# A change to a kernel

A Trainium2 kernel in raw Bass. Each change is traced through the code before it is run; then its result is given, and at the end why.

## The inputs

From the reference program:

~~~python
D_MODEL = 1024
BATCH = 1
SEQ = 512
DEPTH = 1
DEC_BATCH = 8
DEC_SEQ = 4
PAST_LEN = 2048
PAGE_SIZE = 128
HEAD_DIM = 64
D_ATT = D_MODEL
N_ATT_HEADS = D_ATT // HEAD_DIM
D_SSM = D_MODEL
N_SSM_HEADS = D_SSM // HEAD_DIM
N_SSM_GROUPS = 2
D_STATE = 128
CONV_WIDTH = 4
CONV_DIM = D_SSM + 2 * N_SSM_GROUPS * D_STATE
SSD_CHUNK = 128
D_MIX = D_ATT + D_SSM
DILATED_CONFIGS = ((128, 1), (512, 4), (2048, 16))
MAX_WINDOW = 2048
ATT_BLOCK = 128
PEER_HEADS = 8
PEER_NKEYS = 128
PEER_EXPERTS = PEER_NKEYS * PEER_NKEYS
PEER_TOPK = 16
PEER_DKEY = 256
PEER_BLOCK = 128
LN_EPS = 1e-5
RMS_EPS = 1e-5
ALPHA = (2 * DEPTH) ** 0.25
BETA = (8 * DEPTH) ** -0.25
Q_OFF = 0
K_OFF = D_ATT
V_OFF = 2 * D_ATT
Z_OFF = 3 * D_ATT
XBC_OFF = Z_OFF + D_SSM
DT_OFF = XBC_OFF + CONV_DIM
N_IN = DT_OFF + N_SSM_HEADS
kernel_name = 'hybrid_ssd_dilated_peer_step'
~~~

The reference program's inputs, by name, type and shape:

~~~text
x_prompt: float32 [1, 512, 1024]
x_sample: float32 [8, 4, 1024]
cache_k: float32 [1, 8, 2048, 16, 64]
cache_v: float32 [1, 8, 2048, 16, 64]
state_conv: float32 [1, 8, 3, 1536]
state_ssm: float32 [1, 8, 16, 64, 128]
w_in: float32 [1, 1024, 5648]
conv_w: float32 [1, 1536, 4]
conv_b: float32 [1, 1536]
dt_bias: float32 [1, 16]
a_log: float32 [1, 16]
d_skip: float32 [1, 16]
ssm_norm_g: float32 [1, 1024]
w_out: float32 [1, 2048, 1024]
ln1_g: float32 [1, 1024]
ln1_b: float32 [1, 1024]
peer_wq: float32 [1, 1024, 2048]
peer_keys: float32 [1, 2, 128, 128]
peer_u: float32 [1, 16384, 1024]
peer_v: float32 [1, 16384, 1024]
ln2_g: float32 [1, 1024]
ln2_b: float32 [1, 1024]
~~~

## The kernel

This version passes the check below. Parts that the changes do not touch are left out, as marked.

~~~python
import math
from contextlib import ExitStack
import numpy as np
import concourse.bass as bass
from concourse import mybir
F32 = mybir.dt.float32
U32 = mybir.dt.uint32
F32R = mybir.dt.float32r
I32 = mybir.dt.int32
ALU = mybir.AluOpType
ACT = mybir.ActivationFunctionType
AX = mybir.AxisListType
P = 128
D = 1024
DC = D // P
# ... lines 16 to 20 left out
TILES = QT + 1
# ... lines 22 to 32 left out
PH, PK, TOPK = 8, 128, 16
# ... lines 34 to 37 left out
SLAB = 32
GRP = 4
DT = 3
DEN = DT * P
FOLD = P // NS
RING = 8
# ... lines 44 to 61 left out
def constants():
# ... lines 63 to 90 left out
    for name, a in cols.items():
        at[name] = (n, a.shape[1])
        parts.append(a)
# ... lines 94 to 99 left out
        self.sem, self.base, self.n = sem, 0, 0
# ... lines 101 to 112 left out
def layer(nc, t):
    ctx = ExitStack()
    with ctx:
        def sem(name):
            return ctx.enter_context(nc.semaphore(name))
        KW = 256
        overlays = []
        def overlay(at, *dims, kind=F32):
            n = len(overlays)
            with nc.sbuf_tensor(f"under{n}", [P, int(at * KW)], F32):
                with nc.sbuf_tensor(f"overlay{n}", [P, int(np.prod(dims))], kind) as tensor:
                    overlays.append((tensor, dims))
# ... lines 125 to 207 left out
        def copy_cache(sp, side, x):
            src, dst = (("cache_k", "o_ks"), ("cache_vall", "o_vsall"))[side]
            cutout = lambda ap, lo: ap.rearrange("b s d -> b (s d)")[:, bass.ds(x * CHUNK + lo, CHUNK)]\
# ... lines 211 to 215 left out
        def sp_project(sp):
# ... lines 217 to 221 left out
            with sp.Fori(0, BLOCKS // 4) as x:
# ... lines 223 to 232 left out
        def act_project(act):
# ... lines 234 to 242 left out
            with act.Fori(0, 4) as x:
# ... lines 244 to 246 left out
            with act.Fori(0, 4) as x:
# ... lines 248 to 251 left out
            with act.Fori(0, 3) as x:
                for s in range(4):
                    hi(x + 8, s, (rows_ready, x * 10 + (5 if s < 2 else 10)))
        def pool_project(pool):
# ... lines 256 to 262 left out
            with pool.Fori(0, BLOCKS // 4) as x:
                for s in range(4):
                    pool.wait_ge(w_hi, x * 4 + (s + 1))
                    pool.tensor_tensor(ws[1][:, s], wraw[:, s], ws[0][:, s].bitcast(F32), ALU.subtract).then_inc(w_lo, 1)
        def dve_split_x(dve):
            for c in range(DC):
                dve.wait_ge(x_hi, c + 1)
                dve.tensor_tensor(xs[1][:, c, 0:TOK], xraw[:, c], xs[0][:, c, 0:TOK].bitcast(F32), ALU.subtract).then_inc(x_lo, 1)
            dve.wait_ge(x_hi, DC + 1)
            dve.tensor_tensor(dtw[1], dtw_raw, dtw[0].bitcast(F32), ALU.subtract).then_inc(x_lo, 1)
        def pe_project(pe):
# ... lines 274 to 282 left out
            with pe.Fori(0, FT // 4) as x:
# ... lines 284 to 292 left out
            with pe.Fori(0, VG // 2) as x:
# ... lines 294 to 302 left out
        def dve_project(dve):
# ... lines 304 to 307 left out
            with dve.Fori(0, XF // 4) as x:
# ... lines 309 to 313 left out
            with dve.Fori(0, 4) as x:
# ... lines 315 to 320 left out
            with dve.Fori(0, VG // 2) as x:
# ... lines 322 to 325 left out
        after = {}
        def dve_dt(dve):
# ... lines 328 to 339 left out
            after["ratio"] = step(dve.tensor_scalar(ratio, tmpb, 1.0, 1e-30, ALU.subtract, ALU.max))
# ... lines 341 to 973 left out
        def dve_ssd_run(dve):
            dve.wait_ge(normg_in, 16)
            dve.wait_ge(consts_in, 96)
            def differ(i):
# ... lines 978 to 982 left out
                dve_ssd.count_done(i, "wdiff", dve.tensor_tensor(wend[0:r, i], bank[0:r, b0 + 3, H:2 * H], tmpa[0:r, i], ALU.subtract))
# ... lines 984 to 1108 left out
        def layer_norm(dve, n, i, dst, work, g, b, product, loaded):
# ... lines 1110 to 1125 left out
            step(dve.tensor_scalar(x, x, mv[0:r, s, 0:1], mv[0:r, s, 1:2], ALU.subtract, ALU.mult))
# ... lines 1127 to 1231 left out
                        mm = pe.matmul(bank[0:NS, 6 + half, :], const("fold"), fsb[:, half * 512:(half + 1) * 512], start=True, stop=True)
                    mm.then_inc(mixed, 1)
                mm = tile(3, c, use(32 + c))
                mm.then_inc(mixed, 1) if c == 15 else mm.then_inc(w_used, 1)
                if c == 7:
                    turn_h(pe, 2)
                if c == 13:
                    turn_h(pe, 3)
            turn_h(pe, 4)
        def turn_h(pe, n):
            i = ORDER[n]
            pe.wait_ge(ln_step.sem, lnm["out", n])
            if n:
                pe.wait_ge(h_lo, 2 * n)
            for c in range(DC):
                mm = pe.transpose(bank[:, 4 + c // 4, (c % 4) * P:(c % 4) * P + rows(i)], h1[0:rows(i), i, c * P:(c + 1) * P],
                                  ident[0:rows(i), 0:rows(i)])
                if c % 4 == 3:
                    mm.then_inc(h_turned, 1)
        def turned_h(i, k):
            return bank[:, 4 + k, :].rearrange("p (c n) -> p c n", n=P)[:, :, 0:rows(i)]
        def low_h(dve, n):
            i = ORDER[n]
            for k in range(2):
                dve.wait_ge(h_hi, 2 * n + k + 1)
                hi, lo = (x[:, 4 * k:4 * k + 4, i * P:i * P + rows(i)] for x in hh)
                dve.tensor_tensor(lo, turned_h(i, k), hi.bitcast(F32), ALU.subtract).then_inc(h_lo, 1)
        def dve_out(dve):
            dve.wait_ge(ln_in, 32)
            act_ssd.wait(dve, QT, "last_kept")
            for s in range(2):
                dve.wait_ge(hn_stored[s], 16 * (NB // 2))
            def norm(n):
                i = ORDER[n]
                def loaded():
                    dve.wait_ge(xres_in[n % 2], 16 * (n // 2 + 1))
                    dve.wait_ge(mixed, n + 1)
                    return xres[0:rows(i), n % 2]
                b0 = 6 if i == QT else 2 * (i % 2)
                layer_norm(dve, n, i, h1[0:rows(i), i], hpre, lng, lnb, bank[0:rows(i), b0:b0 + 2, :], loaded)
            norm(0)
            norm(1)
            low_h(dve, 0)
            low_h(dve, 1)
            norm(2)
            norm(3)
            low_h(dve, 2)
            low_h(dve, 3)
            norm(4)
            low_h(dve, 4)
        def act_out(act):
            for n, i in enumerate(ORDER):
                if n == 2:
                    act.wait_ge(w_used, 15 + 16)
                    act.copy(fsb.rearrange("p (b n) -> p b n", b=2), bank[:, 6:8, :]).then_inc(fold_in, 1)
                act_root(act, n, i)
                for k in range(2):
                    act.wait_ge(h_turned, 2 * n + k + 1)
                    act.copy(hh[0][:, 4 * k:4 * k + 4, i * P:i * P + rows(i)], turned_h(i, k)).then_inc(h_hi, 1)
            for g in range(1, FOLD):
                act.dma_start(h1[g * NS:(g + 1) * NS, QT], h1[0:NS, QT]).then_inc(h_folded, 16)
        h_folded = sem("h_folded")
        QF = 2 * PH
        qT, skT = cut(66, 2, TOK), cut(74, 2, P)
        uraw = [overlay(at, DC, P) for at in (75, 79, 159, 163)]
        us = overlay(84, 4, DC, P, kind=F32R), overlay(50, 4, DC, P, kind=F32R)
        u_in, u_hi, u_lo = [sem(f"u_in{s}") for s in range(4)], sem("u_hi"), sem("u_lo")
        sall = cut(10, TILES, QF, PK)
        skT_in = sem("skT_in")
        q_ready, q_kept, s_ready, s_kept = (sem(n) for n in ("q_ready", "q_kept", "s_ready", "s_kept"))
        sall_zeroed = sem("sall_zeroed")
        def sp_query(sp):
            sp.dma_start(skT, t["peer_keys"]).then_inc(skT_in, 16)
            for s in range(4):
                sp.dma_start(uraw[s], t["peer_wq"][s]).then_inc(u_in[s], 16)
            copy_cache(sp, 1, 4)
            with sp.Fori(1, QF // 4) as k:
                for s in range(4):
                    sp.wait_ge(u_lo, k * 4 + (s - 3))
                    sp.dma_start(uraw[s], t["peer_wq"][bass.ds(k * 4 + s, 1)].rearrange("f p c n -> p (f c) n")).then_inc(u_in[s], 16)
# ... lines 1312 to 1317 stand in the diff
            def lo(a, s):
                pool.wait_ge(u_hi, a + 1)
                pool.tensor_tensor(us[1][:, s], uraw[s], us[0][:, s].bitcast(F32), ALU.subtract).then_inc(u_lo, 1)
            with pool.Fori(0, (QF + 2 * AHEAD) // 4) as x:
                for s in range(4):
                    lo(x * 4 + s, s)
            pool.wait_ge(topk.sem, after["sparse"])
            def early_row(g):
                if g >= 4:
                    pool.wait_ge(erow_done, g - 3)
                pool.indirect_dma_start(ering[g % 4], None, t["peer_rows"], bass.IndirectOffsetOnAxis(ap=rows3[:, g:g + 1], axis=0))\
                    .then_inc(erow_in[g % 4], 16)
            for g in range(4):
                early_row(g)
            for n in range(DT * AHEAD):
                lo(QF + 2 * AHEAD + n, n % 4)
                if n >= 4 and n % 2 == 0 and n // 2 + 2 < EARLY_ROWS:
# ... lines 1335 to 1340 stand in the diff
            pe.wait_ge(ln_step.sem, lnm["out", QT])
            pe.sem_inc(s_ready, 2)
            def query(f, s):
                pe.wait_ge(u_lo, f + 1)
                pe.wait_ge(q_kept, f + 1)
                for half in range(2):
                    for c in range(DC):
                        mm = product(pe, bank[:, 2 * (s % 2) + half, 0:HALF], [w[:, s, c] for w in us],
                                     [h[:, c, half * HALF:(half + 1) * HALF] for h in hh], c == 0, c == DC - 1)
                mm.then_inc(q_ready, 1)
            def score(f, s):
                pe.wait_ge(q_kept, f + 3)
                pe.wait_ge(s_kept, f * 2 + 2)
                for i in range(TILES):
                    mm = pe.matmul(bank[0:rows(i), 4 + 2 * (s % 2) + i // QT, (i % QT) * P:(i % QT + 1) * P],
                                   qT[:, s % 2, i * P:i * P + rows(i)], skT[:, s % 2], start=True, stop=True)
                mm.then_inc(s_ready, 1)
            with pe.Fori(0, QF // 4) as k:
                for s in range(5):
                    if s < 4:
                        query(k * 4 + s, s)
                    if s:
                        score(k * 4 + (s - 1), s - 1)
        def act_query(act):
            act.sem_inc(q_kept, 2)
            act.wait_ge(mixed, TILES)
            for s in range(4):
                hi_of(act, s, 0)
            with act.Fori(0, QF // 4) as k:
                for s in range(4):
                    f = k * 4 + s
                    act.wait_ge(q_ready, f + 1)
                    act.wait_ge(s_ready, f + 1)
                    act.copy(qT[:, s % 2].rearrange("p (h n) -> p h n", h=2), bank[:, 2 * (s % 2):2 * (s % 2) + 2, 0:HALF]).then_inc(q_kept, 1)
                    hi_of(act, s, k + 1)
        def dve_query(dve):
            dve.sem_inc(s_kept, 4)
            dve.wait_ge(sall_zeroed, 1)
            with dve.Fori(0, QF // 4) as k:
                for s in range(4):
                    f = k * 4 + s
                    dve.wait_ge(s_ready, f + 3)
                    dve.tensor_copy(sall[:, 0:QT, bass.ds(f, 1)].rearrange("p i o n -> p i (o n)"),
                                    bank[:, 4 + 2 * (s % 2), :].rearrange("p (i n) -> p i n", n=P)).then_inc(s_kept, 1)
                    dve.tensor_copy(sall[0:NS, QT, bass.ds(f, 1)].rearrange("p o n -> p (o n)"), bank[0:NS, 5 + 2 * (s % 2), 0:P]).then_inc(s_kept, 1)
        K8 = 8
        sc, sv = cut(100, QF, PK), cut(108, QF, TOPK)
        su = cut(109, QF, TOPK).bitcast(U32)
        si = cut(110, QF, TOPK)
        FULL = TOPK // 2
        CAND = TOPK + (FULL - 1) * FULL + TOPK - FULL
        cand = cut(111, PH, CAND)
        cv, cu, ca = cut(119, PH, TOPK), cut(119.5, PH, TOPK).bitcast(U32), cut(120, PH, TOPK).bitcast(U32)
        caf = cut(120.5, 2, PH, TOPK)
        cb_ = cut(121.5, PH, TOPK).bitcast(U32)
        first_, last_, row_ = cut(114, PH, TOPK), cut(114.5, PH, TOPK), cut(115, PH, TOPK)
        hot = cut(122, PH, TOPK, TOPK)
        chosen = cut(130, 3, PH * TOPK)
        hsum, hrec = cut(131.5, PH), cut(131.6, PH)
        slotT = cut(133, 3, DEN)
        rows3, w3, gate3 = cut(138, SLOTS).bitcast(U32), cut(139, SLOTS), cut(138.5, SLOTS)
        rows4, gate4 = cut(140, SLOTS).bitcast(U32), cut(140.5, SLOTS)
        rowsS, gateS, wS = cut(139.5, SLOTS_S).bitcast(U32), cut(139.625, SLOTS_S), cut(139.75, SLOTS_S)
        PER_ROWS, APART = TOPK // 2, 14
        EARLY_ROWS = DT * PER_ROWS
        ering = [cut(34 + 4 * r, D) for r in range(4)]
        erow_in, erow_done, h_copied = [sem(f"erow_in{s}") for s in range(4)], sem("erow_done"), sem("h_copied")
        picked, gate_exp, ch_turned, ch_kept = sem("picked"), sem("gate_exp"), sem("ch_turned"), sem("ch_kept")
        topk = Steps(sem("topk"))
        PER_TILE = 1 + 5 * QF + 4 + 5 * PH + 11 + 2 * 3 + 3
        SPARSE_TILE = PER_TILE + 2
        cv2 = cut(132, PH, TOPK)
        def dve_topk(dve):
            step = topk
            dve.wait_ge(s_kept, 2 * QF + 4)
            NEGBIG = -3.0e38
            fences = []
            searched = [0]
            def between(row):
                searched[0] += 1
                if row and searched[0] % APART == 0 and searched[0] // APART <= PER_ROWS:
                    row(searched[0] // APART - 1)
            def fence():
                step.wait(dve)
                fences.append(0)
# ... lines 1426 to 1441 left out
            def tile(scores, exps, kept, row=None):
                searched[0] = 0
                step(dve.tensor_copy(sc, scores))
                step.wait(dve)
                top16(lambda f: sc[:, f], PK, lambda f, k: sv[:, f, K8 * k:K8 * k + K8], lambda f, k: su[:, f, K8 * k:K8 * k + K8], QF, row)
                step.wait(dve)
                step(dve.tensor_copy(si, su))
                v = sv.rearrange("p (h s) k -> p h s k", s=2)
                spread = lambda x, n: x.unsqueeze(3).to_broadcast([P, PH, x.shape[2], n])
                step(dve.tensor_tensor(cand[:, :, 0:TOPK], v[:, :, 0, 0:1].to_broadcast([P, PH, TOPK]), v[:, :, 1], ALU.add))
                step(dve.tensor_tensor(cand[:, :, TOPK:CAND - FULL].rearrange("p h (a b) -> p h a b", b=FULL), spread(v[:, :, 0, 1:FULL], FULL),
                                       v[:, :, 1, 0:FULL].unsqueeze(2).to_broadcast([P, PH, FULL - 1, FULL]), ALU.add))
                step(dve.tensor_tensor(cand[:, :, CAND - FULL:], v[:, :, 0, FULL:], v[:, :, 1, 0:1].to_broadcast([P, PH, FULL]), ALU.add))
                step.wait(dve)
                top16(lambda f: cand[:, f], CAND, lambda f, k: cv[:, f, K8 * k:K8 * k + K8],
                      lambda f, k: cu[:, f, K8 * k:K8 * k + K8], PH, row)
                step.wait(dve)
                step(dve.tensor_scalar(ca, cu, 3, None, ALU.logical_shift_right))
                step(dve.tensor_scalar(cb_, cu, 7, None, ALU.bitwise_and))
                step.wait(dve)
                step(dve.tensor_copy(caf[:, 0], ca))
                step(dve.tensor_copy(caf[:, 1], cb_))
                step.wait(dve)
                step(dve.scalar_tensor_tensor(last_, caf[:, 0], float(FULL + 1), caf[:, 1], ALU.is_equal, ALU.mult))
                step(dve.tensor_scalar(first_, caf[:, 0], 1.0, float(FULL), ALU.is_equal, ALU.mult))
                step(dve.tensor_scalar(row_, caf[:, 0], -1.0, 0.0, ALU.add, ALU.max))
                step.wait(dve)
                step(dve.tensor_tensor(caf[:, 0], row_, last_, ALU.add))
                step(dve.tensor_tensor(first_, first_, last_, ALU.subtract))
                step.wait(dve)
                step(dve.tensor_tensor(caf[:, 1], caf[:, 1], first_, ALU.add))
                step(dve.tensor_tensor(cv2, cv, cv[:, :, 0:1].to_broadcast([P, PH, TOPK]), ALU.subtract))
                shifted = step.n
                step.wait(dve)
                if kept is not None:
                    dve.wait_ge(ch_turned, kept)
                iv = si.rearrange("p (h s) k -> p h s k", s=2)
                for side in range(2):
                    step(dve.tensor_tensor(hot, caf[:, side].unsqueeze(3).to_broadcast([P, PH, TOPK, TOPK]),
                                           const("iota")[:, 0:TOPK].unsqueeze(1).unsqueeze(1).to_broadcast([P, PH, TOPK, TOPK]), ALU.is_equal))
                    step.wait(dve)
                    step(dve.tensor_tensor(hot, hot, iv[:, :, side].unsqueeze(2).to_broadcast([P, PH, TOPK, TOPK]), ALU.mult))
                    step.wait(dve)
                    step(dve.tensor_reduce(chosen[:, side].rearrange("p (h k) -> p h k", k=TOPK), hot, AX.X, ALU.add))
                    step.wait(dve)
                dve.wait_ge(gate_exp, exps)
                step(dve.tensor_reduce(hsum, cv2, AX.X, ALU.add))
                step.wait(dve)
                step(dve.reciprocal(hrec, hsum))
                step.wait(dve)
                step(dve.tensor_tensor(chosen[:, 2].rearrange("p (h k) -> p h k", k=TOPK), cv2,
                                       hrec.unsqueeze(2).to_broadcast([P, PH, TOPK]), ALU.mult))
                step.wait(dve)
                return shifted
            for s, (i, r, to, gates) in enumerate(((DT, P, rows3, gate3), (QT, NS, rows4, gate4))):
                shifted = tile(sall[:, i], s + 1, None)
                if s == 0:
                    after["shifted_sparse"] = shifted
                step(dve.scalar_tensor_tensor(to[0:r], chosen[0:r, 0], float(PK), chosen[0:r, 1], ALU.mult, ALU.add))
                step(dve.tensor_copy(gates[0:r], chosen[0:r, 2]))
                step.wait(dve)
            after["sparse"] = step.base + step.n
            dve.wait_ge(h_copied, 1)
            with dve.Fori(0, DT) as i:
                step.enter(i, PER_TILE)
                def early_dot(r):
                    at = ering[r % 4].rearrange("p (b n) -> p b n", b=2)
                    dve.wait_ge(erow_in[r % 4], i * (16 * PER_ROWS // 4) + 16 * (r // 4 + 1))
                    dve.scalar_tensor_tensor(at, at, 1.0, bank[:, 4:6, :], ALU.mult, ALU.mult, accum_out=w3[:, bass.ds(i * PER_ROWS + r, 1)]).then_inc(erow_done, 1)
                after["shifted"] = step.outer + tile(sall[:, bass.ds(i, 1)].rearrange("p o f n -> p (o f) n"), i + 3, i + 1, early_dot)
            step.leave(DT)
            after["topk"] = after["sparse"] + DT * PER_TILE
        AHEAD = 16
        EARLY, SLABS = AHEAD * TILES, DEN // SLAB
        UPS = 3
        TAIL = EARLY + SLABS * UPS
        ORDER_IN_SLAB = (("u", 0, 0), 0, ("u", 0, 1), 1, 2, ("u", 1, 0), 3, ("u", 1, 1), 4, 5, ("u", 2, 0), 6, ("u", 2, 1), 7)
        LEAD, KEEP_LAG = 2, 3
        slab = [cut(10, PK, SLAB), cut(26, PK, SLAB)]
        aring = cut(66, 4, DEN)
        hot_a, hot_b = cut(100, 2, 4, P), cut(104, 2, 4, P)
# ... lines 1523 to 1529 stand in the diff
        row_in = [sem(f"row_in{r}") for r in range(RING)]
        row_done = sem("row_done")
# ... lines 1532 to 1539 stand in the diff
            pool.wait_ge(folded, 16 * 2 * FOLD)
            pool.wait_ge(erow_done, EARLY_ROWS)
            tables = (t["peer_rows"], t["peer_v"].rearrange("a p n -> (a p) n"))
            def gather(g):
                table, j = tables[(g + EARLY_ROWS) // UROWS], (g + EARLY_ROWS) % UROWS
                at = rows3[:, j:j + 1] if j < SLOTS else rowsS[:, j - SLOTS:j - SLOTS + 1]
# ... lines 1546 to 1552 stand in the diff
                sp.sem_inc(a_stored[s], 16)
            for s in range(2):
                sp.sem_inc(slab_stored[s], 16)
            def fetch(a, s, free):
                sp.wait_ge(*free)
                sp.dma_start(uraw[s], t["peer_u"][bass.ds(a, 1)].rearrange("a p c n -> p (a c) n")).then_inc(u_in[s], 16)
            def keep(a, s, g):
                sp.wait_ge(gelu_done, a + 5)
                sp.dma_start(t["act"][bass.ds(g, 1), :, s].rearrange("g p n -> p (g n)"), aring[:, s]).then_inc(a_stored[s], 16)
            for s in range(4):
                fetch(s, s, (u_lo, s + (QF - 3)))
            with sp.Fori(0, EARLY // 4) as x:
                for s in range(4):
                    fetch(x * 4 + (s + 4), s, (u_lo, x * 4 + (s + QF + 1)))
                    keep(x * 4 + s, s, x)
            def keep_slab(n):
                sp.wait_ge(g_kept, n * GS + (GS + 4))
# ... lines 1570 to 1576 stand in the diff
                if n:
                    keep_slab(n - 1)
                for k in range(UPS):
                    next_row(EARLY + n * UPS + k)
            sp.wait_ge(slab_stored[0], 16 * (1 + SLABS // 2))
            for k in range(GRP):
                sp_rows(sp, 0, 0, k)
            sp.wait_ge(hot_ready, DEN // 4)
            for s in range(4):
                sp.wait_ge(a_stored[s], 32)
            sp_gelus(sp, 0, 0)
            keep_slab(SLABS - 1)
            for a in range(TAIL, PK):
                next_row(a)
                if a == TAIL + 3:
                    sp.wait_ge(slab_stored[1], 16 * (1 + SLABS // 2))
                    sp_gates(sp, 0, 0)
            for a in range(PK - KEEP_LAG, PK):
                keep(a, a % 4, a // 4)
        def act_up(act):
            act.wait_ge(s_ready, QF + 2)
            act.wait_ge(s_kept, 2 * QF + 4)
            act.copy(bank[:, 4:6, :], h1[:, DT].rearrange("p (b n) -> p b n", b=2)).then_inc(h_copied, 1)
            act.sem_inc(ch_kept, 1)
            act.sem_inc(gelu_done, 4)
            act.sem_inc(g_kept, 4)
            def gelu(a, s, q):
                act.wait_ge(u_done, a + 1)
                act.wait_ge(a_stored[s], q * 16 + 16)
                act.activation(aring[:, s], bank[:, s, 0:DEN], ACT.Gelu).then_inc(gelu_done, 1)
            def block(i, shifted):
                for n in range(AHEAD):
                    a, q = i * AHEAD + n, i * (AHEAD // 4) + n // 4
                    gelu(a, n % 4, q)
                    hi_of(act, n % 4, q + (QF // 4 + 1))
                    if n == AHEAD - 6:
                        act.wait_ge(topk.sem, shifted)
                        act.activation(cv2, cv2, ACT.Exp).then_inc(gate_exp, 1)
            with act.Fori(0, 2) as i:
                block(i, i * SPARSE_TILE + after["shifted_sparse"])
            with act.Fori(0, DT) as i:
                block(i + 2, i * PER_TILE + after["shifted"])
                act.wait_ge(ch_turned, i + 2)
                act.copy(slotT[:, :, bass.ds(i * P, P)], bank[:, 6, 0:3 * P].rearrange("p (j n) -> p j n", j=3)).then_inc(ch_kept, 1)
            act.wait_ge(topk.sem, after["sparse"])
            for g in range(FOLD):
                for dst, src in ((rowsS, rows4), (gateS, gate4)):
                    act.dma_start(dst[g * NS:(g + 1) * NS], src[0:NS, g * SLOTS_S:(g + 1) * SLOTS_S]).then_inc(folded, 16)
            def next_row(a):
                gelu(a, a % 4, a // 4)
                if a + 4 < PK:
                    hi_of(act, a % 4, (QF + a) // 4 + 1)
            for n in range(SLABS):
                act.wait_ge(slab_stored[n % 2], 16 * (n // 2 + 1))
                for what in ORDER_IN_SLAB:
                    if isinstance(what, tuple):
                        if what[2] == 1:
                            next_row(EARLY + n * UPS + what[1])
                        continue
                    w = n * GS + what
                    act.wait_ge(g_done, w + 3)
                    act.copy(slab[n % 2][:, :, 4 * what:4 * what + 4].rearrange("p a n -> p n a"),
                             bank[:, 4 + w % 4, :].rearrange("p (n a) -> p n a", a=P)).then_inc(g_kept, 1)
            for a in range(TAIL, PK):
                next_row(a)
        def pe_up(pe):
            pe.sem_inc(ch_turned, 1)
            pe.sem_inc(g_done, 2)
            pe.wait_ge(q_kept, QF + 2)
            pe.wait_ge(s_kept, 2 * QF + 4)
            def up(a, s, low):
                pe.wait_ge(*low)
                pe.wait_ge(gelu_done, a + 1)
                for c in range(DC):
                    mm = product(pe, bank[:, s, 0:DEN], [w[:, s, c] for w in us], [h[:, c, 0:DEN] for h in hh], c == 0, c == DC - 1)
                mm.then_inc(u_done, 1)
            with pe.Fori(0, 2 * AHEAD // 4) as x:
                for s in range(4):
                    up(x * 4 + s, s, (u_lo, x * 4 + (s + QF + 1)))
            with pe.Fori(0, DT) as i:
                for n in range(AHEAD):
                    a = i * AHEAD + (2 * AHEAD + n)
                    up(a, n % 4, (u_lo, a + (QF + 1)))
                pe.wait_ge(topk.sem, i * PER_TILE + (after["sparse"] + PER_TILE))
                pe.wait_ge(ch_kept, i + 1)
                for j in range(3):
                    mm = pe.transpose(bank[:, 6, j * P:(j + 1) * P], chosen[:, j], ident)
                mm.then_inc(ch_turned, 1)
            pe.wait_ge(ch_kept, DT + 1)
# ... lines 1666 to 1672 stand in the diff
                if k == 1:
                    mm.then_inc(u_done, 1)
            for n in range(SLABS):
                for what in ORDER_IN_SLAB:
                    if isinstance(what, tuple):
                        half_up(EARLY + n * UPS + what[1], what[2])
                        continue
                    w = n * GS + what
                    pe.wait_ge(hot_ready, w + 1)
                    pe.wait_ge(g_kept, w + 1)
                    for j in range(4):
                        mm = pe.matmul(bank[:, 4 + w % 4, j * P:(j + 1) * P], hot_b[:, w % 2, j], hot_a[:, w % 2, j], start=True, stop=True)
                    mm.then_inc(g_done, 1)
            for a in range(TAIL, PK):
                for k in range(2):
                    half_up(a, k)
        def dot(dve, r, turn, h, w, j):
            dve.wait_ge(row_in[r], turn * 16 + 16)
            dve.scalar_tensor_tensor(gring[r], gring[r], 1.0, h, ALU.mult, ALU.mult, accum_out=w[:, bass.ds(j, 1)]).then_inc(row_done, 1)
        def weighted_row(dve, r, turn, acc, w, j, g):
            dve.wait_ge(row_in[r], turn * 16 + 16)
            dve.wait_ge(row_done, g)
            dve.scalar_tensor_tensor(acc, gring[r], w[:, bass.ds(j, 1)], acc, ALU.mult, ALU.add).then_inc(row_done, 1)
        def dve_onehots(dve):
# ... lines 1697 to 1706 stand in the diff
                    dve.wait_ge(g_done, w + 1)
                    dve.tensor_tensor(hot_a[:, w % 2], const("iota").unsqueeze(1).to_broadcast([P, 4, P]),
                                      slotT[:, 0, w * 4:w * 4 + 4].unsqueeze(2).to_broadcast([P, 4, P]), ALU.is_equal)
                    for j in range(4):
# ... lines 1711 to 1723 stand in the diff
        ga = overlay(50, 8, DEN, kind=F32R), overlay(62, 8, DEN, kind=F32R)
        agrp = [cut(at, GRP, DEN) for at in (132, 142)]
        ggrp = [cut(at, GRP * DEN) for at in (26, 32)]
        vraw, vs = overlay(10, 4, D), (overlay(152, 8, D, kind=F32R), overlay(75, 8, D, kind=F32R))
        prod = [overlay(184, DEN), overlay(140, DEN)]
        acc3, accS = cut(38, D), cut(148, D)
        a_in, gate_in = [sem(f"a_in{s}") for s in range(2)], [sem(f"gate_in{s}") for s in range(2)]
        vraw_in = [sem(f"vraw_in{s}") for s in range(4)]
        v_hi, v_lo, ga_hi, ga_lo, weighted, vp_done = (sem(n) for n in ("v_hi", "v_lo", "ga_hi", "ga_lo", "weighted", "vp_done"))
        w_gelu, w_ready, acc_zeroed = sem("w_gelu"), sem("w_ready"), sem("acc_zeroed")
        PAIRS = GROUPS // 2
        DONE = SLAB_ROWS + TAIL_ROWS
        LATE_ROWS = 2 * UROWS - EARLY_ROWS - DONE
        def sp_rows(sp, x, par, k):
            a = x * 8 + (par * GRP + k)
            sp.wait_ge(v_lo, a + 1)
            sp.dma_start(vraw[:, k], t["peer_v"][bass.ds(a, 1)].rearrange("a p n -> p (a n)")).then_inc(vraw_in[k], 16)
        def sp_gelus(sp, x, par):
            g = x * 2 + par
            sp.wait_ge(weighted, g * GRP + 4)
            sp.dma_start(agrp[par], t["act"][bass.ds(g, 1)].rearrange("g p k n -> p (g k) n")).then_inc(a_in[par], 16)
        def sp_gates(sp, x, par):
            g = x * 2 + par
            sp.dma_start(ggrp[par].rearrange("p (s a n) -> p s (a n)", a=GRP, n=SLAB),
                         t["gate"].rearrange("s p a n -> p s (a n)")[:, :, bass.ds(g * (GRP * SLAB), GRP * SLAB)])\
                .then_inc(gate_in[par], 16)
        def sp_values(sp):
            for s in range(2):
                sp.wait_ge(slab_stored[s], 16 * (1 + SLABS // 2))
            for s in range(4):
                sp.wait_ge(a_stored[s], 16 * (GROUPS + 1))
            sp.wait_ge(u_done, PK)
            def group(x, par):
                sp_gelus(sp, x, par)
                sp_gates(sp, x, par)
                for k in range(GRP):
                    sp_rows(sp, x, par, k)
            group(0, 1)
            with sp.Fori(1, PAIRS) as x:
                for par in range(2):
                    group(x, par)
            sp.wait_ge(copied, 16 * 32)
        def act_values(act):
            for s in range(4):
                act.wait_ge(a_stored[s], 16 * (GROUPS + 1))
            def pair(x):
                for j in range(8):
                    par, k = j // GRP, j % GRP
                    act.wait_ge(vp_done, x * 8 + (j + 1))
                    act.wait_ge(vraw_in[k], x * 32 + (16 * par + 16))
                    act.copy(vs[0][:, j], vraw[:, k]).then_inc(v_hi, 1)
                    act.wait_ge(weighted, x * 8 + (j + 9))
                    act.copy(ga[0][:, j], prod[j % 2]).then_inc(ga_hi, 1)
            with act.Fori(0, 5) as x:
                pair(x)
            act.wait_ge(row_done, SLOTS - EARLY_ROWS)
            act.activation(w3, w3, ACT.Gelu).then_inc(w_gelu, 1)
            with act.Fori(5, 7) as x:
                pair(x)
            act.wait_ge(row_done, UROWS - EARLY_ROWS)
            act.activation(wS, wS, ACT.Gelu).then_inc(w_gelu, 1)
            with act.Fori(7, PAIRS) as x:
                pair(x)
        def pe_values(pe):
            pe.sem_inc(vp_done, 8)
            pe.wait_ge(gelu_done, PK + 4)
            pe.wait_ge(g_kept, SLABS * GS + 4)
            def pair(x, first=False, last=False):
                for j in range(8):
                    pe.wait_ge(ga_lo, x * 8 + (j + 3))
                    pe.wait_ge(v_lo, x * 8 + (j + 5))
                    for i in range(DT):
                        for half in range(2):
                            mm = product(pe, bank[:, 2 * i + half, :], [w[:, j, i * P:(i + 1) * P] for w in ga],
                                         [v[:, j, half * 512:(half + 1) * 512] for v in vs], first and j == 0, last and j == 7)
                    mm.then_inc(vp_done, 1)
            pair(0, first=True)
            with pe.Fori(1, PAIRS - 1) as x:
                pair(x)
            pair(PAIRS - 1, last=True)
        def dve_values(dve):
            dve.sem_inc(ga_lo, 2)
            dve.wait_ge(slab_stored[0], 16 * (1 + SLABS // 2))
            dve.wait_ge(slab_stored[1], 16 * (1 + SLABS // 2))
            dve.wait_ge(u_done, PK)
            dve.wait_ge(g_done, SLABS * GS + 2)
            for s in range(4):
                dve.wait_ge(a_stored[s], 16 * (GROUPS + 1))
            dve.memset(acc3, 0.0).then_inc(acc_zeroed, 1)
            dve.memset(accS, 0.0).then_inc(acc_zeroed, 1)
            def gate_rows(n, w, gates):
                dve.wait_ge(w_gelu, n)
                dve.tensor_tensor(w, w, gates, ALU.mult).then_inc(w_ready, 1)
                dve.wait_ge(w_ready, n)
            def late_row(r):
                g = DONE + r
                j = g + EARLY_ROWS
                if j == UROWS:
                    dve.wait_ge(acc_zeroed, 2)
                    gate_rows(1, w3, gate3)
                if j == UROWS + SLOTS:
                    dve.wait_ge(folded, 16 * 2 * FOLD)
                    gate_rows(2, wS, gateS)
                if j < SLOTS:
                    dot(dve, g % RING, g // RING, h1[:, DT], w3, j)
                elif j < UROWS:
                    if j == SLOTS:
                        dve.wait_ge(h_folded, 16 * (FOLD - 1))
                    dot(dve, g % RING, g // RING, h1[:, QT], wS, j - SLOTS)
                elif j < UROWS + SLOTS:
                    weighted_row(dve, g % RING, g // RING, acc3, w3, j - UROWS, g)
                else:
                    weighted_row(dve, g % RING, g // RING, accS, wS, j - UROWS - SLOTS, g)
            for a in range(PK):
                par, k, j = a // GRP % 2, a % GRP, a % 8
                rows_here = range(a * LATE_ROWS // PK, (a + 1) * LATE_ROWS // PK)
                if k == 0:
                    dve.wait_ge(a_in[par], 16 * (a // 8 + 1))
                    dve.wait_ge(gate_in[par], 16 * (a // 8 + 1))
                dve.wait_ge(ga_lo, a + 1)
                dve.tensor_tensor(prod[j % 2].rearrange("p (s n) -> p s n", n=SLAB),
                                  agrp[par][:, k].rearrange("p (s n) -> p s n", n=SLAB),
                                  ggrp[par].rearrange("p (s a n) -> p s a n", a=GRP, n=SLAB)[:, :, k], ALU.mult).then_inc(weighted, 1)
                dve.wait_ge(v_hi, a + 1)
                dve.tensor_tensor(vs[1][:, j], vraw[:, k], vs[0][:, j].bitcast(F32), ALU.subtract).then_inc(v_lo, 1)
                for r in rows_here[0:1]:
                    late_row(r)
                dve.wait_ge(ga_hi, a + 1)
                dve.tensor_tensor(ga[1][:, j], prod[j % 2], ga[0][:, j].bitcast(F32), ALU.subtract).then_inc(ga_lo, 1)
                for r in rows_here[1:]:
                    late_row(r)
        ln2_in, y_stored = sem("ln2_in"), [sem(f"y_stored{s}") for s in range(2)]
        unfolded = sem("unfolded")
        lng2, lnb2, hpre2, yres = cut(108, D), cut(112, D), cut(116, 2, D), cut(124, 2, D)
        LAST = (DT, QT, 0, 1, 2)
        def sp_final(sp):
            sp.wait_ge(row_done, 2 * UROWS - EARLY_ROWS)
            sp.dma_start(lng2, t["ln2_g"]).then_inc(ln2_in, 16)
            sp.dma_start(lnb2, t["ln2_b"]).then_inc(ln2_in, 16)
            for n, i in enumerate(LAST):
                sp.wait_ge(ln_step.sem, lnm["out", TILES + n])
                s = (TILES + n) % 2
                sp.dma_start(t["o_y"][i * P:i * P + rows(i)], yres[0:rows(i), s]).then_inc(y_stored[s], 16)
            sp.wait_ge(y_stored[1], 48)
            sp.wait_ge(y_stored[0], 32)
        def pe_final(pe):
            pe.wait_ge(row_done, 2 * UROWS - EARLY_ROWS)
# ... lines 1871 to 1873 left out
        def dve_final(dve):
            dve.wait_ge(ln2_in, 32)
            for n, i in enumerate(LAST):
                def loaded(n=n, i=i):
                    if i == DT:
                        dve.wait_ge(row_done, 2 * UROWS - EARLY_ROWS)
                    elif i == QT:
                        dve.wait_ge(unfolded, 1)
                    else:
                        dve.wait_ge(vp_done, PK + 8)
# ... lines 1884 to 1952 left out
def lay_out(a):
# ... lines 1954 to 1960 left out
    ins = {
# ... lines 1962 to 1978 left out
        "peer_u": f["peer_u"][0].reshape(PK, PK, DC, P).transpose(0, 3, 2, 1),
        "peer_v": f["peer_v"][0].reshape(PK, PK, D),
# ... lines 1981 to 1990 left out
def kernel(**inputs):
# ... lines 1992 to 1997 left out
    t["gate"] = nc.dram_tensor("gate", (DEN // SLAB, P, PK, SLAB), F32, kind="Internal").ap()
    t["act"] = nc.dram_tensor("act", (PK // GRP, P, GRP, DEN), F32, kind="Internal").ap()
# ... lines 2000 to 2012 left out
~~~

## The check

Each version is built for the chip and then run in the instruction-level simulator with its race detector on. The run must end, and the outputs must be finite and agree with the reference within bounds. A version can fail by a data race, a semaphore race, a deadlock, NaN or inf, wrong values, a read of memory that it has not written, or a refusal by the build. The simulator fills memory that was never written with NaN and refuses most reads of bytes that still belong to an earlier tile.

## Change 1, to the kernel above

~~~diff
--- before.py
+++ after.py
@@ -1312,6 +1312,7 @@
         def hi_of(act, s, q):
             act.wait_ge(u_in[s], q * 16 + 16)
             act.copy(us[0][:, s], uraw[s]).then_inc(u_hi, 1)
+        query_lo = []
         def pool_query(pool):
             pool.wait_ge(mixed, TILES)
             pool.memset(sall[:, QT], 0.0).then_inc(sall_zeroed, 1)
@@ -1335,6 +1336,7 @@
                     early_row(n // 2 + 2)
             for s in range(LEAD):
                 lo(QF + EARLY + s, s)
+            query_lo.append(lo)
         def pe_query(pe):
             pe.wait_ge(h_lo, 2 * TILES)
             pe.wait_ge(skT_in, 16)
@@ -1523,7 +1525,6 @@
         gring = [cut(108 + 4 * r, D) for r in range(6)] + [cut(42, D), cut(46, D)]
         a_stored = [sem(f"a_stored{s}") for s in range(4)]
         u_done, gelu_done = sem("u_done"), sem("gelu_done")
-        u_lo2 = sem("u_lo2")
         hot_ready, g_done, g_kept = (sem(n) for n in ("hot_ready", "g_done", "g_kept"))
         slab_stored = [sem(f"slab_stored{s}") for s in range(2)]
         folded = sem("folded")
@@ -1532,8 +1533,9 @@
         GS = SLAB // 4
         GROUPS = PK // GRP
         UROWS = SLOTS + SLOTS_S
-        ROW_TURNS = (2, 5, 7)
+        ROW_TURNS = (1, 2, 4, 5, 7)
         SLAB_ROWS, TAIL_ROWS = SLABS * len(ROW_TURNS), (PK - TAIL) * 2
+        DONE_ROWS = SLAB_ROWS + TAIL_ROWS
         def pool_gather(pool):
             pool.wait_ge(topk.sem, after["topk"])
             pool.wait_ge(ch_turned, DT + 1)
@@ -1546,7 +1548,19 @@
                 if g >= RING:
                     pool.wait_ge(row_done, g - RING + 1)
                 pool.indirect_dma_start(gring[g % RING], None, table, bass.IndirectOffsetOnAxis(ap=at, axis=0)).then_inc(row_in[g % RING], 16)
-            for g in range(2 * UROWS - EARLY_ROWS):
+            def low(a):
+                if EARLY + LEAD <= a < PK:
+                    query_lo[0](QF + a, a % 4)
+            for g in range(RING):
+                gather(g)
+            g = RING
+            for a in range(EARLY, PK):
+                low(a + LEAD)
+                for k in range(2):
+                    if g < DONE_ROWS and (a >= TAIL or k * UPS + (a - EARLY) % UPS < len(ROW_TURNS)):
+                        gather(g)
+                        g += 1
+            for g in range(g, 2 * UROWS - EARLY_ROWS):
                 gather(g)
         def sp_up(sp):
             for s in range(4):
@@ -1570,7 +1584,7 @@
                 sp.dma_start(t["gate"][n], slab[n % 2]).then_inc(slab_stored[n % 2], 16)
             def next_row(a):
                 if a + 4 < PK:
-                    fetch(a + 4, a % 4, (u_lo, QF + a + 1) if a < EARLY + LEAD else (u_lo2, a - (EARLY + LEAD) + 1))
+                    fetch(a + 4, a % 4, (u_lo, QF + a + 1))
                 if a >= EARLY + KEEP_LAG:
                     keep(a - KEEP_LAG, (a - KEEP_LAG) % 4, (a - KEEP_LAG) // 4)
             for n in range(SLABS):
@@ -1666,7 +1680,7 @@
             def half_up(a, k):
                 s = a % 4
                 if k == 0:
-                    pe.wait_ge(*((u_lo, QF + a + 1) if a < EARLY + LEAD else (u_lo2, a - (EARLY + LEAD) + 1)))
+                    pe.wait_ge(*((u_lo, QF + a + 1)))
                     pe.wait_ge(gelu_done, a + 1)
                 for c in range(k * DC // 2, (k + 1) * DC // 2):
                     mm = product(pe, bank[:, s, 0:DEN], [w[:, s, c] for w in us], [h[:, c, 0:DEN] for h in hh], c == 0, c == DC - 1)
@@ -1697,10 +1711,6 @@
             dve.sem_inc(weighted, 8)
             dve.sem_inc(v_lo, 4)
             dve.wait_ge(ch_kept, DT + 1)
-            def low(a):
-                if EARLY + LEAD <= a < PK:
-                    dve.wait_ge(u_hi, QF + a + 1)
-                    dve.tensor_tensor(us[1][:, a % 4], uraw[a % 4], us[0][:, a % 4].bitcast(F32), ALU.subtract).then_inc(u_lo2, 1)
             for n in range(SLABS):
                 for k in range(GS):
                     w = n * GS + k
@@ -1711,13 +1721,10 @@
                         at = lambda row: slotT[:, row, w * 4 + j:w * 4 + j + 1]
                         mm = dve.tensor_scalar(hot_b[:, w % 2, j], const("iota"), at(1), at(2), ALU.is_equal, ALU.mult)
                     mm.then_inc(hot_ready, 1)
-                    if k in (0, 3, 6):
-                        low(EARLY + n * UPS + k // 3 + LEAD)
                     if k in ROW_TURNS:
                         g = n * len(ROW_TURNS) + ROW_TURNS.index(k)
                         dot(dve, g % RING, g // RING, h1[:, DT], w3, g + EARLY_ROWS)
             for a in range(TAIL, PK):
-                low(a + LEAD)
                 for k in range(2):
                     g = SLAB_ROWS + (a - TAIL) * 2 + k
                     dot(dve, g % RING, g // RING, h1[:, DT], w3, g + EARLY_ROWS)
~~~

### Trace

1. The diff, in order.
   - `query_lo = []` is a Python list at layer scope, filled at the end of `pool_query` with the closure `lo`.
   - `u_lo2` is removed.
   - `ROW_TURNS` goes from (2, 5, 7) to (1, 2, 4, 5, 7). `DONE_ROWS` is new. `SLAB_ROWS` changes, and with it `DONE` and `LATE_ROWS` in the values phase.
   - `pool_gather` interleaves `low(a)` (writes `us[1]`, reads `uraw` and `us[0]`, increments `u_lo`) with gathers into `gring`.
   - `next_row` in `sp_up` and `half_up` on PE wait on `u_lo` at QF+a+1.
   - `dve_onehots` loses its subtraction and the `u_hi` wait, and does five dots per slab.

2. Numbers. DEN = 384, SLABS = 12, TILES = 5, EARLY = 80, TAIL = 80+36 = 116, PK = 128, RING = 8, EARLY_ROWS = 3·8 = 24. The definition of SLOTS is left out, but `rows3` at 138, `gate3` at 138.5 and `w3` at 139 are spaced for 128 words, which is PH·TOPK. `rowsS` at 139.5 and `gateS` at 139.625 give SLOTS_S = 32. UROWS = 160. SLAB_ROWS was 36 and becomes 60, and TAIL_ROWS = 24. DONE was 60 and becomes 84. LATE_ROWS = 320-24-DONE was 236 and becomes 212.

3. Does the `u_lo` count fit? `pool_query` runs `lo` up to `lo(QF + EARLY + s, s)` for s = 0, 1, so blocks up to a = 81 are counted: QF+82. `low` starts at EARLY+LEAD = 82 with slot 82%4 = 2, waits `u_hi` ≥ QF+83 and brings `u_lo` to QF+83. PE waits QF+a+1 = QF+83 for it. At the last, Pool's a = 125 gives `low(127)` and QF+128. The guards in a+126 and a+127 skip. Each block is counted once, on one engine.

4. Can Pool overwrite `us[1]` while PE reads it? `low(a)` waits for `u_hi` of block a, which ACT issues after `gelu(a-4)`, and that waits `u_done` ≥ a-3. PE is finished with the slot. SP refills `uraw` only after `u_lo` ≥ QF+a+1, which is Pool's completed read. Both directions are held by semaphores. The subtraction has SBUF operands only, so GpSimd's lack of PSUM access is not touched.

5. Gather count per slab. `k * UPS + (a - EARLY) % UPS < 5` admits indices 0,3 at the first block, 1,4 at the second, 2 at the third: five. Eight go first, so slab n issues g = 8+5n to 12+5n, waiting `row_done` from 1+5n to 5+5n, which are dots 5n to 5n+4, all of slab n. The rows for those dots were gathered by the end of slab n-1 (up to 7+5n).

6. Could the slab phase lock up between Pool, PE and DVE? In slab n, `low(82+3n)` needs `u_hi` of that block, hence `gelu(78+3n)`, already past. The gathers next need the dots at k = 1 and 2. The one-hot at k = 2 waits `g_done` ≥ w+1, with base 2, so PE group 0 of the slab. PE reaches it with block 80+3n, whose low part Pool made in the slab before. `low(83+3n)` and `low(84+3n)` serve the next slab. No cycle appears. In the tail, a = 116 issues g = 68, 69 needing dots 60, 61, whose rows are in; g reaches 84 at a = 123. The remaining gathers start at 84.

7. Removed from DVE: the `u_hi` wait and the `u_lo2` increments. `dve_values` reuses the 75 region for `vs[1]` after `dve.wait_ge(u_done, PK)`; the last `u_done` follows PE's wait for `u_lo` QF+128, so Pool's reads there are ordered before. The fill of `query_lo` needs `pool_query` traced first; the call order is left out.

8. Dots in the slabs and the tail: g up to 83, column g+24 = 107 < 128, so `h1[:, DT]` and `w3` remain the right operands. `late_row` starts at g = 84, ring slot 84%8 = 4, turn 10. Consistent with the Pool side.

9. Now the values phase, where DONE has moved. `late_row(r)` has g = 84+r and j = g+24 = 108+r. At j == UROWS = 160, r = 52, it calls `gate_rows(1, w3, gate3)`, which begins `dve.wait_ge(w_gelu, n)` with n = 1. At which a does r = 52 fall? `a * 212 // 128`: a = 31 gives 6572//128 = 51; a = 32 gives 53. So `rows_here` at a = 31 is 51, 52, and r = 52 is in `rows_here[1:]`.

10. Who raises `w_gelu` to 1? ACT, after `with act.Fori(0, 5) as x: pair(x)`, that is after blocks 0 to 39, then `act.wait_ge(row_done, SLOTS - EARLY_ROWS)` = 104. For block 32 (x = 4, j = 0) ACT waits `weighted` ≥ 32+9 = 41. `weighted` begins at 8 by `dve.sem_inc(weighted, 8)` and DVE adds one per a. Stopped within a = 31, DVE has made 32 of them: 40. The 41st is issued at a = 32, behind the blocked wait on the same DVE queue.

11. Was this met before the change? With DONE = 60, j == 160 at r = 76; `41*236//128` = 75 and `42*236//128` = 77, so a = 41. ACT's block 39 needs `weighted` 48, given at a = 39. The old position stood past the fifth pair, so it passed. The ACT split at 5 pairs was not altered by the diff.

12. Could `row_done` or another increment free it? `w_gelu` is incremented only by the two `act.activation` lines, both after the five pairs. ACT's `v_hi` copy for a = 32 may go, yet its next wait on 41 holds. DVE's `wait_ge(w_gelu, 1)` is never met. PE and Pool then run dry too.

13. The second gate at j = 288: r = 180, a = 108, after ACT's seventh pair (block 55); harmless, though not reached.

14. Weighing: Pool's new stream, its counts and slot reuse hold up on the printed lines. The shift of DONE from 60 to 84 brings the first weighted row to a = 31 while ACT's Gelu of `w3` needs DVE to reach a = 39. That is a circular wait on every schedule. The forecast is a deadlock in the values phase.

Verdict before the run: it deadlocks (chance of passing: 3 in 100).

### Result

The version deadlocked.

~~~text
DeadlockException: Deadlock detected!
simulate(): machine quiescent with 7 timeline(s) still parked — deadlock:
  Core 0: ACT waits for DVE, DVE waits for ACT.
  The program has branches, so an instruction said to be still to come may never run.
  Core 0: ACT is stuck at I-6597 (TensorCopy, kernel.py:1783): weighted (Sem245) is 40 and must be >= 41. DVE I-3727 (TensorTensor, kernel.py:1851) would add 1, but comes 4 instructions after I-3719, where DVE is stuck; 95 more instructions would add to it.
  Core 0: DVE is stuck at I-3719 (TensorTensor, kernel.py:1823): w_gelu (Sem247) is 0 and must be >= 1. ACT I-6666 (Activation, kernel.py:1787) would add 1, but comes 38 instructions after I-6597, where ACT is stuck; 1 more instruction would add to it.
  Core 0: SP is stuck at I-15587 (FusedRegOps, just before kernel.py:1747): v_lo (Sem242) is 36 and must be >= 37. DVE I-3729 (TensorTensor, kernel.py:1855) would add 1, but comes 5 instructions after I-3719, where DVE is stuck; 95 more instructions would add to it.
  Core 0: PL is stuck at I-7821 (RegisterMove, just before kernel.py:1550): row_done (Sem232) is 136 and must be >= 137. DVE I-3723 (TensorScalarPtr, kernel.py:1709) would add 1, but comes 2 instructions after I-3719, where DVE is stuck; 159 more instructions would add to it.
  Core 0: PE is stuck at I-14125 (RegisterAlu, just before kernel.py:139): ga_lo (Sem244) is 34 and must be >= 35. DVE I-3734 (TensorTensor, kernel.py:1859) would add 1, but comes 8 instructions after I-3719, where DVE is stuck; 95 more instructions would add to it.
~~~

## Trying a fix

Steps 9 to 12 found this. DVE, at I-3719 in block 31, needs `w_gelu` 1; ACT, at I-6597 in block 32, needs `weighted` 41 and sees 40. The repair must put the Gelu of `w3` in front of any block whose `weighted` count follows late row 52.

~~~diff
--- before.py
+++ after.py
@@ -1782,9 +1782,9 @@
                     act.wait_ge(weighted, x * 8 + (j + 9))
                     act.copy(ga[0][:, j], prod[j % 2]).then_inc(ga_hi, 1)
-            with act.Fori(0, 5) as x:
+            with act.Fori(0, 3) as x:
                 pair(x)
             act.wait_ge(row_done, SLOTS - EARLY_ROWS)
             act.activation(w3, w3, ACT.Gelu).then_inc(w_gelu, 1)
-            with act.Fori(5, 7) as x:
+            with act.Fori(3, 7) as x:
                 pair(x)
             act.wait_ge(row_done, UROWS - EARLY_ROWS)
~~~

ACT now leaves its first loop after block 23, needing `weighted` 32, which DVE gives at a = 23. Row 19, the dot that brings `row_done` to 104, falls at a = 12, so neither wait can close a circle before a = 31. The second Gelu keeps its place: its 136 is reached with row 51, and its gate falls at a = 109. The remaining risk is a race in the untested weighted rows, which seems small since their waits are unchanged. Chance of passing: 90 in 100.

The patched version passed the check.

The run confirms that neither the waits nor the weighted rows behind the gate fail in the simulator; the patched version was not run on a chip. The patch cures the fault and keeps all of the change. The Gelu of `w3` no longer comes behind blocks 24 to 39. By the printed counts `act.Fori(0, 4)` would also do, with block 31 as its last. The split stays a fixed number.

## Why change 1 failed

The deciding rule is in the code: two in-order streams must not each wait for an increment that stands behind the other's wait. Before the change, `DONE` = 60 put the gate at a = 41, beyond the a = 39 that ACT's fifth pair needed. The Trainium skill's PSUM page states that the ScalarE and VectorE queues are strict FIFO, so a chip would hang too.

The trace in hindsight. The forecast was right. Steps 9 and 10 decided it, and step 11's account of the old position recounts correctly.

Step 13 is false in "r = 180, a = 108": 108·212//128 = 178 and 109·212//128 = 180, so a = 108 holds rows 178 and 179, and r = 180 falls at a = 109. Nothing hangs on it.

Step 2 inferred SLOTS = 128 and SLOTS_S = 32 from buffer spacing. The printed `row_done` of 136 at the stalled gate agrees with their sum of 160. Step 7 left the tracing order of `pool_query` and `pool_gather` open. The failing version was built and ran into the values phase, which settles it.

To carry over. When a change moves work between phases and so alters a derived start index such as `DONE`, recompute at which trip the later loop meets its cross-engine wait, and compare it with the fixed trip split on the engine that must answer.
